# Reordering the prompt mixer's first two query blocks across TensorE, ScalarE and VectorE, with new PSUM banks for the first gate pair

A Trainium2 kernel in raw Bass, reviewed for correctness before it was run.

## The reference

~~~python
import jax, jax.numpy as jnp
from jax import lax
import numpy as np
D_MODEL = 1024
BATCH = 1
SEQ = 2048
DEPTH = 1
DEC_BATCH = 8
DEC_SEQ = 4
PAST_LEN = 4096
PAGE_SIZE = 128
N_HEADS = 8
N_KV_HEADS = 2
HEAD_DIM = 64
GROUP = N_HEADS // N_KV_HEADS
ATTN_W = N_HEADS * HEAD_DIM
KV_W = N_KV_HEADS * HEAD_DIM
WINDOW = 128
LRU_W = D_MODEL // 2
LRU_BLOCKS = 8
LRU_BW = LRU_W // LRU_BLOCKS
CONV_W = 4
LRU_C = 8.0
MIX_W = ATTN_W + LRU_W
IN_W = ATTN_W + 2 * KV_W + 2 * LRU_W
Q_END = ATTN_W
K_END = Q_END + KV_W
V_END = K_END + KV_W
X_END = V_END + LRU_W
D_FF = -(-8 * D_MODEL // (3 * 256)) * 256
EPS = 1e-6
NEG = -1e30
kernel_name = "hymba_swa_sink_rglru_decoder_step"
def _rmsnorm(x, g):
    xf = x.astype(jnp.float32)
    y = xf * lax.rsqrt(jnp.mean(xf * xf, axis=-1, keepdims=True) + EPS) * g.astype(jnp.float32)
    return y.astype(x.dtype)
def _alibi_slopes():
    return jnp.exp2(-8.0 * jnp.arange(1, N_HEADS + 1, dtype=jnp.float32) / N_HEADS)
def _sink_attend(q, kb, vb, dist, sinks):
    s = jnp.einsum('bnqkgd,bnskd->bnkgqs', q, kb).astype(jnp.float32) * (HEAD_DIM ** -0.5)
    slopes = _alibi_slopes().reshape(N_KV_HEADS, GROUP, 1, 1)
    valid = ((dist >= 0) & (dist < WINDOW))[None, :, None, None]
    distf = dist.astype(jnp.float32)[None, :, None, None]
    s = jnp.where(valid, s - slopes * distf, NEG)
    sink = sinks.astype(jnp.float32).reshape(N_KV_HEADS, GROUP, 1, 1)
    m = jnp.maximum(jnp.max(s, axis=-1, keepdims=True), sink)
    p = jnp.exp(s - m)
    p = p / (jnp.sum(p, axis=-1, keepdims=True) + jnp.exp(sink - m))
    out = jnp.einsum('bnkgqs,bnskd->bnqkgd', p.astype(vb.dtype), vb)
    B, n, Tq = out.shape[:3]
    return out.reshape(B, n * Tq, ATTN_W)
def _attn_prompt(q, k, v, sinks):
    B, T = q.shape[:2]
    nb = T // WINDOW
    qb = q.reshape(B, nb, WINDOW, N_KV_HEADS, GROUP, HEAD_DIM)
    def band(t):
        tb = t.reshape(B, nb, WINDOW, N_KV_HEADS, HEAD_DIM)
        prev = jnp.pad(tb[:, :-1], ((0, 0), (1, 0), (0, 0), (0, 0), (0, 0)))
        return jnp.concatenate([prev, tb], axis=2)
    i = jnp.arange(WINDOW)[:, None]
    j = jnp.arange(2 * WINDOW)[None, :]
    d = WINDOW + i - j
    first = (jnp.arange(nb)[:, None, None] == 0) & (j[None] < WINDOW)
    dist = jnp.where(first, -1, d[None])
    out = _sink_attend(qb, band(k), band(v), dist, sinks)
    return out, k[:, -WINDOW:], v[:, -WINDOW:]
def _attn_sample(q, k, v, ck, cv, sinks):
    T = q.shape[1]
    kall = jnp.concatenate([ck.astype(k.dtype), k], axis=1)
    vall = jnp.concatenate([cv.astype(v.dtype), v], axis=1)
    i = jnp.arange(T)[:, None]
    j = jnp.arange(WINDOW + T)[None, :]
    dist = (WINDOW + i - j)[None]
    out = _sink_attend(q[:, None], kall[:, None], vall[:, None], dist, sinks)
    return out, kall[:, -WINDOW:], vall[:, -WINDOW:]
def _causal_conv(x, prefix, w, b):
    T = x.shape[1]
    xp = jnp.concatenate([prefix.astype(x.dtype), x], axis=1)
    out = b + w[0] * xp[:, 0:T]
    for kk in range(1, CONV_W):
        out = out + w[kk] * xp[:, kk:kk + T]
    return out, xp[:, T:]
def _block_diag(x, w, b):
    B, T = x.shape[:2]
    xr = x.reshape(B, T, LRU_BLOCKS, LRU_BW)
    return jnp.einsum('btnd,nde->btne', xr, w).reshape(B, T, LRU_W) + b
def _rg_lru(x, h0, w_a, b_a, w_i, b_i, lam):
    xf = x.astype(jnp.float32)
    r = jax.nn.sigmoid(_block_diag(x, w_a, b_a).astype(jnp.float32))
    ig = jax.nn.sigmoid(_block_diag(x, w_i, b_i).astype(jnp.float32))
    log_a = -LRU_C * r * jax.nn.softplus(-lam.astype(jnp.float32))
    a = jnp.exp(log_a)
    bterm = jnp.sqrt(-jnp.expm1(2.0 * log_a)) * (ig * xf)
    def step(h, ab):
        a_t, b_t = ab
        h = a_t * h + b_t
        return h, h
    h_last, hs = lax.scan(step, h0.astype(jnp.float32), (jnp.swapaxes(a, 0, 1), jnp.swapaxes(bterm, 0, 1)))
    return jnp.swapaxes(hs, 0, 1).astype(x.dtype), h_last
def _layer(x, mode, ck, cv, conv_prefix, h0, g_mix, w_in, b_in, attn_sinks, conv_w, conv_b,
           w_a, b_a, w_i, b_i, lam, w_out, b_out, g_ffn, w_ffn_in, w_ffn_out):
    B, T, _ = x.shape
    u = _rmsnorm(x, g_mix)
    z = u @ w_in + b_in
    q, k, v, xb, yb = jnp.split(z, [Q_END, K_END, V_END, X_END], axis=-1)
    q = q.reshape(B, T, N_KV_HEADS, GROUP, HEAD_DIM)
    k = k.reshape(B, T, N_KV_HEADS, HEAD_DIM)
    v = v.reshape(B, T, N_KV_HEADS, HEAD_DIM)
    if mode == 'prompt':
        attn, nk, nv = _attn_prompt(q, k, v, attn_sinks)
    else:
        attn, nk, nv = _attn_sample(q, k, v, ck, cv, attn_sinks)
    xc, nconv = _causal_conv(xb, conv_prefix, conv_w, conv_b)
    lru, nh = _rg_lru(xc, h0, w_a, b_a, w_i, b_i, lam)
    mix = jnp.concatenate([attn, lru * jax.nn.gelu(yb)], axis=-1)
    h = x + mix @ w_out + b_out
    gate, up = jnp.split(_rmsnorm(h, g_ffn) @ w_ffn_in, [D_FF], axis=-1)
    y = h + (jax.nn.silu(gate) * up) @ w_ffn_out
    return y, nk, nv, nconv, nh
def setup_inputs(seed: int = 0) -> dict:
    key = jax.random.key(seed)
    ks = jax.random.split(key, 23)
    def nrm(k, shape, scale):
        return jax.random.normal(k, shape, jnp.float32) * scale
    u = jax.random.uniform(ks[16], (DEPTH, LRU_W), jnp.float32, minval=0.9, maxval=0.999)
    return {
        'x_prompt': nrm(ks[0], (BATCH, SEQ, D_MODEL), 1.0),
        'x_sample': nrm(ks[1], (DEC_BATCH, DEC_SEQ, D_MODEL), 1.0),
        'cache_k': nrm(ks[2], (DEPTH, DEC_BATCH, WINDOW, N_KV_HEADS, HEAD_DIM), 1.0),
        'cache_v': nrm(ks[3], (DEPTH, DEC_BATCH, WINDOW, N_KV_HEADS, HEAD_DIM), 1.0),
        'state_conv': nrm(ks[4], (DEPTH, DEC_BATCH, CONV_W - 1, LRU_W), 1.0),
        'state_h': nrm(ks[5], (DEPTH, DEC_BATCH, LRU_W), 0.5),
        'g_mix': 1.0 + nrm(ks[6], (DEPTH, D_MODEL), 0.02),
        'w_in': nrm(ks[7], (DEPTH, D_MODEL, IN_W), D_MODEL ** -0.5),
        'b_in': nrm(ks[8], (DEPTH, IN_W), 0.02),
        'attn_sinks': nrm(ks[9], (DEPTH, N_HEADS), 0.5),
        'conv_w': nrm(ks[10], (DEPTH, CONV_W, LRU_W), CONV_W ** -0.5),
        'conv_b': nrm(ks[11], (DEPTH, LRU_W), 0.02),
        'w_a': nrm(ks[12], (DEPTH, LRU_BLOCKS, LRU_BW, LRU_BW), LRU_BW ** -0.5),
        'b_a': nrm(ks[13], (DEPTH, LRU_W), 0.02),
        'w_i': nrm(ks[14], (DEPTH, LRU_BLOCKS, LRU_BW, LRU_BW), LRU_BW ** -0.5),
        'b_i': nrm(ks[15], (DEPTH, LRU_W), 0.02),
        'lam': jnp.log(u) - jnp.log1p(-u),
        'w_out': nrm(ks[17], (DEPTH, MIX_W, D_MODEL), MIX_W ** -0.5),
        'b_out': nrm(ks[18], (DEPTH, D_MODEL), 0.02),
        'g_ffn': 1.0 + nrm(ks[19], (DEPTH, D_MODEL), 0.02),
        'w_ffn_in': nrm(ks[20], (DEPTH, D_MODEL, 2 * D_FF), D_MODEL ** -0.5),
        'w_ffn_out': nrm(ks[21], (DEPTH, D_FF, D_MODEL), D_FF ** -0.5),
        'g_final': 1.0 + nrm(ks[22], (D_MODEL,), 0.02),
    }
def reference(x_prompt, x_sample, cache_k, cache_v, state_conv, state_h, g_mix, w_in, b_in,
              attn_sinks, conv_w, conv_b, w_a, b_a, w_i, b_i, lam, w_out, b_out, g_ffn,
              w_ffn_in, w_ffn_out, g_final):
    yp, ys = x_prompt, x_sample
    pk, pv, pc, ph, sk, sv, sc, sh = [], [], [], [], [], [], [], []
    conv0 = jnp.zeros((x_prompt.shape[0], CONV_W - 1, LRU_W), x_prompt.dtype)
    h_zero = jnp.zeros((x_prompt.shape[0], LRU_W), jnp.float32)
    for l in range(DEPTH):
        lp = (g_mix[l], w_in[l], b_in[l], attn_sinks[l], conv_w[l], conv_b[l], w_a[l], b_a[l],
              w_i[l], b_i[l], lam[l], w_out[l], b_out[l], g_ffn[l], w_ffn_in[l], w_ffn_out[l])
        yp, k1, v1, c1, h1 = _layer(yp, 'prompt', None, None, conv0, h_zero, *lp)
        ys, k2, v2, c2, h2 = _layer(ys, 'sample', cache_k[l], cache_v[l], state_conv[l], state_h[l], *lp)
        pk.append(k1); pv.append(v1); pc.append(c1); ph.append(h1)
        sk.append(k2); sv.append(v2); sc.append(c2); sh.append(h2)
    y_prompt = _rmsnorm(yp, g_final)
    y_sample = _rmsnorm(ys, g_final)
    return (y_prompt, y_sample,
            jnp.stack(pk), jnp.stack(pv), jnp.stack(pc), jnp.stack(ph),
            jnp.stack(sk), jnp.stack(sv), jnp.stack(sc), jnp.stack(sh))
_drawn_inputs = setup_inputs
def setup_inputs(seed=0):
    import zlib
    import numpy as np
    out = dict(_drawn_inputs(seed))
    spreads = {}
    factors = {'attn_sinks': 3.665,
     'b_a': 8.0,
     'b_i': 7.953,
     'b_out': 2.689,
     'g_ffn': 3.973,
     'g_final': 2.824}
    for name, (base, spread) in spreads.items():
        noise = np.random.default_rng([zlib.crc32(name.encode()), seed]).standard_normal(out[name].shape)
        drawn = base * np.exp(spread * noise) if base else spread * noise
        out[name] = __import__('jax').numpy.asarray(drawn.astype(out[name].dtype))
    for name, factor in factors.items():
        out[name] = (out[name] * factor).astype(out[name].dtype)
    return out
~~~

## The kernel before

This version passed the check below.

Parts that the change does not touch are left out, as marked.

~~~python
import concourse.bass as bass
from concourse import mybir
from contextlib import ExitStack
F32 = mybir.dt.float32
F32R = mybir.dt.float32r
ALU = mybir.AluOpType
ACT = mybir.ActivationFunctionType
P = 128
WINDOW = 128
HEAD = 64
EPS = 1e-6
GELU_K = 0.7978845608028654
GELU_C = 0.044715
CONV_W = 4
RING = 3
RAW = 2
def branch_order(n):
    order = [("x", 0)]
    for c in range(1, n):
        order += [("x", c), ("y", c - 1)]
    return order + [("y", n - 1)]
class Signal:
    def __init__(self, sem, per_block, step=1, primed=True):
        self.sem, self.per, self.step, self.primed = sem, per_block, step, primed
    def prime(self, eng):
        eng.sem_inc(self.sem, self.per * self.step)
    def wait(self, eng, b, k):
        eng.wait_ge(self.sem, (b * self.per + (self.per if self.primed else 0) + k) * self.step)
    def by(self, ins):
        ins.then_inc(self.sem, self.step)
class Chain:
    def __init__(self, eng, sem):
# ... lines 33 to 41 left out
def hymba_layer(nc, x_p, x_s, cache_k, cache_v, conv_in, h_in, units, vecs, w_a, w_i, sinks_p, sinks_s,
                g_fin, ident_in, dist_in, dist_s_in, per_row,
                y_p, y_s, nk_p, nv_p, nc_p, nh_p, nk_s, nv_s, nc_s, nh_s, d_ff):
    SEQ, DM = x_p.shape[1], x_p.shape[2]
    DB, DT = x_s.shape[0], x_s.shape[1]
    NS = DB * DT
    T = 512
    NB = SEQ // T
    W = T + NS
    QB = T // WINDOW
    KT = DM // P
    NKV = 2
    LC = conv_in.shape[3] // P
    NH = sinks_p.shape[1]
    JT = NH // NKV
    NF = d_ff // P
    FCH = []
# ... lines 59 to 61 left out
    U_K, U_V = 0, 1
    U_Q = [2 + j for j in range(JT)]
    UH = 2 + JT
    ORDER = branch_order(LC)
    U_X = [UH + ORDER.index(("x", c)) for c in range(LC)]
    U_Y = [UH + ORDER.index(("y", c)) for c in range(LC)]
    UO0 = UH + 2 * LC
    U_O = [UH + 2 * LC + m for m in range(KT)]
# ... lines 70 to 74 left out
    NU = at
# ... lines 76 to 80 left out
    def chunks(wide):
        return [(0, W // 2), (W // 2, W)] if wide else [(0, T)]
    def wide_at(b, u):
        return b == 0 and u < U_O[0] or b == NB - 1 and u >= U_O[0]
    JOBS = [(b, u, c) for b in range(NB) for u in range(NU) for c in range(len(chunks(wide_at(b, u))))]
    JOB = {k: i for i, k in enumerate(JOBS)}
    def place_of(b, u, c):
        j = JOB[b, u, c]
        return j - (j > 3)
# ... lines 90 to 92 left out
    with ctx:
# ... lines 94 to 162 left out
        HH = NH // 2
# ... lines 164 to 198 left out
        SC = WINDOW + NS
# ... lines 200 to 223 left out
        bank = [ctx.enter_context(nc.psum_tensor(f"bank{i}", [P, 512], F32)) for i in range(8)]
        G = bank[0:3]
        S = bank[3:5]
        TB = bank[5:7]
        V = bank[7]
        def bank_of(b, u, c):
            return S[0] if JOB[b, u, c] == 3 else G[place_of(b, u, c) % 3]
        def sem(name):
            return ctx.enter_context(nc.semaphore(name))
# ... lines 233 to 274 left out
        NUN = 2 * QB
# ... lines 276 to 287 left out
        gates_done = Signal(sem("gates_done"), LC)
        gates_read = Signal(sem("gates_read"), LC)
        gelu_in = Signal(sem("gelu_in"), LC)
        gelu_th = Signal(sem("gelu_th"), LC)
# ... lines 292 to 314 left out
        setup_act = sem("setup_act")
        setup_done = sem("setup_done")
        xs_in = sem("xs_in")
        smp_in = sem("smp_in")
# ... lines 319 to 327 left out
        VB = 0
        VG1 = VB + UH + 2 * LC
        VBO = VG1 + KT
        VG2 = VBO + KT
        VCW = VG2 + KT
        VCB = VCW + CONV_W * LC
        VBA = VCB + LC
        VBI = VBA + LC
        VLAM = VBI + LC
        VQS = VLAM + LC
        def v(i):
            return vec[:, i:i + 1]
        FIRST_BANK = [TB[0], TB[1], G[0], G[1], G[2], S[0], S[1], V]
        FIRST_DVE = (0, 2, 4, 6)
        FIRST_ACT = (1, 3, 5, 7)
        N_CONST = 10
        N_KV_OUT = 2 + 2 * DT
        N_STATE_OUT = CONV_W - 1 + 3
        def done(eng, b, u, c, wide):
            if wide and u >= 0 and c == 0:
                eng.wait_ge(gemm_half, half_no(b, u))
            else:
                gemm_done.wait(eng, b, u + 1)
        def banks_of(s):
            return TB if s % 2 else S
        def unit_done(eng, b, u):
            gemm_done.wait(eng, b, u + 1)
        def units_read(eng, b, k):
            if 0 < k <= UO0:
                read_in.wait(eng, b, k)
            else:
                freed.wait(eng, b, k - UO0 if k > 0 else k)
        X_AT = [[0, 1], [2, 3], [4, 5], [6, 7]]
        X_ALONG = len(X_AT)
        assert X_ALONG < FCH[-1]
        KEEP = UH + 2 * LC + KT
        keep = nc.dram_tensor("keep", [KEEP, 2, P, KT * P], F32, kind="Internal").ap()
        def is_kept(b, u):
            return b + u // NU >= 1 and u % NU < KEEP
        def splits_before(b, u):
            b, u = b + u // NU, u % NU
            return u if b == 0 else NU + (b - 1) * (NU - KEEP) + max(0, u - KEEP)
        def raw_landed(b, u):
            b, u = b + u // NU, u % NU
# ... lines 372 to 386 left out
        RAW_LAST = KEEP - 5
# ... lines 388 to 393 left out
        END = (0, 1, 2, QB, 3)
        END_BANKS = {0: S, 1: TB, 2: (G[0], G[1]), QB: (G[2], V), 3: S}
        END_EARLY = KT - 2
# ... lines 397 to 456 left out
        def _(pool):
# ... lines 458 to 471 left out
            nc.gpsimd.memset(ones[:, :], 1.0).then_inc(zeroed, 1)
            nc.gpsimd.memset(gates_w[:, :, :, :], 0.0).then_inc(zeroed, 1)
            nc.gpsimd.memset(kT[:, :], 0.0).then_inc(zeroed, 1)
            nc.gpsimd.memset(v_tok[:, :, :], 0.0).then_inc(zeroed, 1)
# ... lines 476 to 532 left out
        def _(pe):
# ... lines 534 to 538 left out
            def smp_by(ins):
                smp[0] += 1
                ins.then_inc(smp_pe, 1)
            def gemm(b, wide, u, hi, lo, tile_ready=None, kts=None, only=None, begins=0):
                kts = kts or list(range(kt_of[u]))
                first = kts[0] == begins
# ... lines 545 to 608 left out
            def y_stat(b, wide):
                sqy_added.wait(pe, b, KT)
                staty_done.by(row_sums(ssum_y, wide))
            def end_T(m, kts):
                pe.wait_ge(yg_ready, kts[-1] + 1)
                o = END_BANKS[m]
                for kt in kts:
                    if m < QB:
                        mm = nc.tensor.transpose(o[kt // 4][:, kt % 4 * P:(kt % 4 + 1) * P],
# ... lines 618 to 622 left out
            def last_rows(b):
                for m in (0, 1):
                    end_T(m, list(range(END_EARLY, KT - 1)))
                sqy_ready.wait(pe, b, KT)
                staty_done.by(row_sums(sq[:, 0], True, False, True))
                for m in (0, 1):
                    yT_done.by(end_T(m, [KT - 1]))
                freed.wait(pe, b, NU - UO0)
                yT_done.by(end_T(2, list(range(KT))))
                stdy_ready.wait(pe, b, 1)
                smp_by(end_T(QB, list(range(KT))))
                pe.wait_ge(end_act, 1)
                pe.wait_ge(end_dve, 1)
                yT_done.by(end_T(3, list(range(KT))))
            def y_T(b, m, o=None):
                if o is None:
# ... lines 639 to 645 left out
            def head(n, wide, b=None):
                if b is not None:
                    gemm(n, wide, U_K, x_hi, x_lo, lambda kt: xlo_ready.wait(pe, n, kt + 1))
                    gemm(n, wide, U_V, x_hi, x_lo)
                if b is not None:
                    y_stat(b, False)
                for j, u in enumerate(U_Q):
                    if b is not None:
                        y_T(b, j)
                    gemm(n, wide, u, x_hi, x_lo)
                if b is not None:
                    y_ready.wait(pe, b, QB)
                values_T(n)
            def mixers(b, last):
                def scores(s):
                    qb, jp = s // 2, s % 2
                    if s == 0:
                        read_in.wait(pe, b, U_Q[1] + 1)
                        y_ready.wait(pe, b, 0)
                    elif s == 1:
                        read_in.wait(pe, b, UH)
                        v_ready.wait(pe, b, 1)
                    elif jp == 0:
                        pTa_ready.wait(pe, b, s)
                        pTb_ready.wait(pe, b, s)
                    else:
                        gates_read.wait(pe, b, qb)
                    for g in range(NKV):
                        r = slice(g * HEAD, (g + 1) * HEAD)
                        for jj in range(2):
                            mm = nc.tensor.matmul(banks_of(s)[g][:, jj * 256:(jj + 1) * 256],
                                                  qT[r, 2 * jp + jj, qb * P:(qb + 1) * P],
                                                  kT[r, qb * P:qb * P + 2 * WINDOW], start=True, stop=True)
                    sc_done.by(mm)
                def probs_T(s):
                    p_normed.wait(pe, b, s + 1)
                    if s % 2:
                        pTa_ready.wait(pe, b, s)
                        pTb_ready.wait(pe, b, s)
                    for n in range(2 * HH):
                        mm = nc.tensor.transpose(S[n // 4][:, n % 4 * P:(n % 4 + 1) * P],
                                                 s_p[:, s % 2, n // 2, n % 2 * P:(n % 2 + 1) * P], ident[:, :])
                    pT_done.by(mm)
                def attend(s):
                    qb, jp = s // 2, s % 2
                    pTa_ready.wait(pe, b, s + 1)
                    pTb_ready.wait(pe, b, s + 1)
                    if jp == 0 and qb > 0:
                        amix_ready.wait(pe, b, qb)
                    for half in range(2):
                        for g in range(NKV):
                            d = slice(g * HEAD, (g + 1) * HEAD)
                            mm = nc.tensor.matmul(V[d, 2 * jp * P:2 * (jp + 1) * P], v_tok[:, qb + half, d],
                                                  pT[:, s % 2, 4 * g + half:4 * g + half + 3:2, :],
                                                  start=(half == 0), stop=(half == 1), skip_group_check=True)
                    av_done.by(mm)
                def gates(c):
                    xc_ready.wait(pe, b, c + 1)
                    sc_read.wait(pe, b, 2 * c + 2)
                    for n in range(2):
                        mm = nc.tensor.matmul(TB[n][:, :], gates_w[:, n, c, :], xc[:, c % 2, :],
                                              start=True, stop=True)
                    gates_done.by(mm)
                for qb in range(QB):
                    s0, s1 = 2 * qb, 2 * qb + 1
                    u0, u1 = UH + s0, UH + s1
                    wide = wide_at(b, u0)
                    if wide:
                        cuts = [3, KT, KT] if qb == 0 else [0, 3, 4]
                    else:
                        cuts = [5, 7, KT] if qb == 0 else [2, 5, 6]
                    tiles = [list(range(i, j)) for i, j in zip([0] + cuts, cuts + [KT])]
                    scores(s0)
                    if qb:
                        scores(s1)
                        attend(s0 - 2)
                        attend(s0 - 1)
                    if wide:
                        gemm(b, wide, u0, x_hi, x_lo, None, None, 0)
                    else:
                        gemm(b, wide, u0, x_hi, x_lo, None, list(range(KT // 2)))
                    if qb == 0:
                        scores(s1)
                    if wide:
                        gemm(b, wide, u0, x_hi, x_lo, None, None, 1)
                        gemm(b, wide, u1, x_hi, x_lo, None, None, 0)
                    else:
                        gemm(b, wide, u0, x_hi, x_lo, None, list(range(KT // 2, KT)))
                    for between, kts in zip((None, lambda: probs_T(s0), lambda: gates(qb), lambda: probs_T(s1)), tiles):
                        if between:
                            between()
                        if kts:
                            gemm(b, wide, u1, x_hi, x_lo, None, kts, 1 if wide else None)
                def mix_ready(kt):
                    if kt >= KT - LC:
                        lmix_ready.wait(pe, b, kt - (KT - LC) + 1)
                    else:
                        amix_ready.wait(pe, b, QB)
                def part(m, kts, c=0):
                    gemm(b, last, U_O[m], a_hi, a_lo, mix_ready, kts, c, KT - LC if kts else 0)
                ahead = [(0, 0), (0, 1), (1, 0)] if last else [(0, 0), (1, 0), (2, 0)]
                recurrent = list(range(KT - LC, KT))
                if last:
                    pe.wait_ge(smp_dve, SMP_DVE_MIX)
                part(0, recurrent[:2])
                part(ahead[1][0], recurrent[:2], ahead[1][1])
                attend(NUN - 2)
                attend(NUN - 1)
                part(ahead[2][0], recurrent[:2], ahead[2][1])
                for m, c in ahead:
                    part(m, recurrent[2:3], c)
                for m, c in ahead:
                    part(m, list(range(KT - LC)), c)
                for m, c in ahead:
                    part(m, recurrent[3:], c)
                if last:
                    part(1, None, 1)
                for u in U_O[2 if last else 3:]:
                    gemm(b, last, u, a_hi, a_lo)
            def sample_load():
                rinvh_ready.wait(pe, 0, 1)
                gates_read.wait(pe, 0, LC)
                pe.wait_ge(smp_in, 16 * 7)
                for bb in range(DB):
# ... lines 770 to 772 left out
                R = CONV_W * DB
# ... lines 774 to 844 left out
            def ffn(b, last):
                f0 = 0
                for ci, nf in enumerate(FCH):
                    for f, (ug, uu) in enumerate(U_IN[ci]):
                        first = ci == 0 and f == 0
                        gemm(b, last, ug, x_hi, x_lo,
                             (lambda kt: hlo_ready.wait(pe, b, kt + 1)) if first else None, None,
                             0 if first else None)
                        if first:
# ... lines 854 to 873 left out
                    for m, u in enumerate(U_OUT[ci]):
                        end = last and ci == len(FCH) - 1
                        ready = (lambda kt, f0=f0: act_ready.wait(pe, b, f0 + kt + 1)) if m == 0 else None
                        if end and m == KT - 1:
                            gemm(b, last, u, a_hi, a_lo, None, None, 0)
# ... lines 879 to 890 left out
                    f0 += nf
            def first_rows(m, kts):
                for kt in kts:
                    mm = nc.tensor.transpose(FIRST_BANK[kt][:, m * P:(m + 1) * P],
# ... lines 895 to 926 left out
            pe.wait_ge(const_in, 16 * N_CONST)
            read_in.wait(pe, 0, UH)
            for b in range(NB - 1):
                mixers(b, False)
# ... lines 931 to 936 left out
        def _(act):
# ... lines 938 to 947 left out
            A = nc.scalar.activation
# ... lines 949 to 989 left out
            def x_normed(n, wide, kt):
                w = W if wide else T
                xn_ready.wait(act, n, kt + 1)
                xhi_ready.by(A(x_hi[:, kt, 0:w], x_n[kt % 4][:, 0:w], ACT.Copy))
            def h_tile(b, wide, m):
                w = W if wide else T
                units_read(act, b, U_O[m] + 1)
                sqh_added.wait(act, b, m)
                sqh_ready.by(A(sq[:, 0, 0:w], hT[:, m, 0:w], ACT.Square))
                hhi_ready.by(A(x_hi[:, m, 0:w], hT[:, m, 0:w], ACT.Copy, scale=v(VG2 + m)))
            def y_tile(b, wide, m):
                w = W if wide else T
                if wide and m == KT - 1:
                    sqy_added.wait(act, b, m)
                    act.wait_ge(freed_half, U_OUT[-1][m] - UO0 + 1)
                    A(sq[:, 0, 0:W // 2], hT[:, m, 0:W // 2], ACT.Square)
                    A(yg[:, m, 0:W // 2], hT[:, m, 0:W // 2], ACT.Copy, scale=gcol[:, m:m + 1])
                    units_read(act, b, U_OUT[-1][m] + 1)
                    sqy_ready.by(A(sq[:, 0, W // 2:W], hT[:, m, W // 2:W], ACT.Square))
                    A(yg[:, m, W // 2:W], hT[:, m, W // 2:W], ACT.Copy, scale=gcol[:, m:m + 1]).then_inc(yg_ready, 1)
                    return
                units_read(act, b, U_OUT[-1][m] + 1)
                sqy_added.wait(act, b, m)
                sqy_ready.by(A(sq[:, 0, 0:w], hT[:, m, 0:w], ACT.Square))
                if wide:
                    A(yg[:, m, :], hT[:, m, :], ACT.Copy, scale=gcol[:, m:m + 1]).then_inc(yg_ready, 1)
            def y_rms(b, wide):
                staty_done.wait(act, b, 1)
# ... lines 1018 to 1021 left out
            def head(n, wide, b=None):
                def value(src, c0, c1):
                    if c1 > T:
                        A(vT_s[:, :], src[:, T - c0:W - c0], ACT.Identity, bias=v(VB + U_V))
                    return A(vT[:, c0:min(c1, T)], src[:, 0:min(c1, T) - c0], ACT.Identity, bias=v(VB + U_V))
                k_moved.wait(act, n, 1)
                read_unit(n, wide, U_K, biased(U_K, lambda c0, c1: kT[:, WINDOW + c0:WINDOW + c1]))
                split(n, U_K + RING)
                read_unit(n, wide, U_V, value)
# ... lines 1031 to 1033 left out
                for j, u in enumerate(U_Q):
                    read_unit(n, wide, u, lambda src, c0, c1: A(
                        qT[:, j, c0:c1], src, ACT.Identity, bias=qb_t[:, j:j + 1], scale=v(VQS + j)))
                    split(n, u + RING)
                    if b is not None:
                        y_store(b, j, y_tok[:, j % 2, :])
                if n == NB - 1:
                    smp_by(A(a_hi[:, :, T:W], mixs[:, :, :], ACT.Copy))
            def mixers(b, last):
                for o in y_out:
                    o.wait(act, b, 0)
                def exps(s):
                    sc_read.wait(act, b, s + 1)
                    for hh in range(HH):
                        A(s_p[:, s % 2, hh, :], s_p[:, s % 2, hh, :], ACT.Exp, bias=nm[:, s % 2, hh:hh + 1],
                          accum_out=rs[:, s % 2, hh:hh + 1])
                    p_ready.by(A(es[:, s % 2, :], sd[:, s % 2, :], ACT.Exp))
                def probs_T(s):
                    pT_done.wait(act, b, s + 1)
                    av_done.wait(act, b, s - 1)
                    pTa_ready.by(A(pT[:, s % 2, 0:4, :], S[0][:, :].rearrange("p (n q) -> p n q", n=4), ACT.Copy))
                def lru_gates(c):
                    gates_done.wait(act, b, c + 1)
                    lmix_f.wait(act, b, c)
                    chain.link(A(ra[:, :], TB[0][:, :], ACT.Tanh, bias=lru_c[:, 0, c:c + 1], scale=0.5))
                    gates_read.by(A(ii[:, :], TB[1][:, :], ACT.Tanh, bias=lru_c[:, 1, c:c + 1], scale=0.5))
                def lru_decay(c, between=None):
                    chain.link(A(qq[:, :], ra[:, :], ACT.Tanh, bias=lru_c[:, 3, c:c + 1], scale=lru_c[:, 3, c:c + 1]))
                    chain.link(A(ra[:, :], ra[:, :], ACT.Exp, bias=lru_c[:, 2, c:c + 1], scale=lru_c[:, 2, c:c + 1]))
                    if between:
                        between()
                    lru_exp.by(A(om[:, :], ra[:, :], ACT.Square))
                def lru_root(c):
                    lru_m.wait(act, b, c + 1)
                    lru_sqrt.by(A(qq[:, :], qq[:, :], ACT.Sqrt, scale=0.25))
                def gelu_tanh(c):
                    gelu_in.wait(act, b, c + 1)
                    gelu_th.by(A(gl[:, c % 2, :], gl[:, c % 2, :], ACT.Tanh))
                def lru_hi(c):
                    lmix_f.wait(act, b, c + 1)
                    lmix_hi.by(A(a_hi[:, KT - LC + c, 0:T], gl[:, c % 2, :], ACT.Copy, scale=0.5))
                def attn_hi(qb):
                    av_done.wait(act, b, 2 * qb + 2)
                    amix_hi.by(A(a_hi[:, 0:4, qb * P:(qb + 1) * P],
                                 V[:, :].rearrange("p (c q) -> p c q", c=4), ACT.Copy))
                def read_branch(s):
                    kind, c = ORDER[s]
                    u = UH + s
                    if kind == "x":
                        xc_ready.wait(act, b, c - 1)
                        read_unit(b, wide_at(b, u), u, biased(u, lambda c0, c1: xb[:, c % 2, CONV_W - 1 + c0:CONV_W - 1 + c1]))
                    else:
                        def branch(src, c0, c1):
                            A(yb[:, c % 2, c0:c1], src, ACT.Identity, bias=v(VB + u))
                            d = min(c1, T)
                            return A(gl[:, c % 2, c0:d], src[:, 0:d - c0], ACT.Square, bias=v(VB + u))
                        lmix_ready.wait(act, b, c - 1)
                        read_unit(b, wide_at(b, u), u, branch)
                    split(b, u + RING)
                for qb in range(QB):
                    s0, s1 = 2 * qb, 2 * qb + 1
                    exps(s0)
                    if qb:
                        attn_hi(qb - 1)
                    exps(s1)
                    if qb:
                        lru_root(qb - 1)
                    read_branch(s0)
                    probs_T(s0)
                    if qb:
                        gelu_tanh(qb - 1)
                    if b == 0 and qb == 0:
                        act.wait_ge(setup_done, 3)
                    lru_gates(qb)
                    if qb:
                        lru_hi(qb - 1)
                    if qb == QB - 1:
                        lru_decay(qb, lambda: probs_T(s1))
                    else:
                        probs_T(s1)
                        lru_decay(qb)
                    read_branch(s1)
                gelu_tanh(LC - 1)
                attn_hi(QB - 1)
                lru_root(LC - 1)
                lru_hi(LC - 1)
                for m, u in enumerate(U_O):
                    if m < KT - 2:
                        split(b, u + RING)
                    h_tile(b, last, m)
                    if m >= KT - 2:
                        split(b, u + RING)
            def sample_exps():
                act.wait_ge(smp_dve, SMP_DVE_S)
                for g in range(NKV):
                    A(s_s[:, g, :], s_s[:, g, :], ACT.Exp, bias=mx_s[:, 1, g:g + 1], accum_out=mx_s[:, 2, g:g + 1])
                smp_by(A(mx_s[:, 3, :], mx_s[:, 4, :], ACT.Exp))
            def sample_gates():
                act.wait_ge(smp_pe, 6)
                for n in range(2):
                    for c in range(LC):
                        ins = A(l_s[n][:, c, :], S[n][:, c * NS:(c + 1) * NS], ACT.Tanh,
                                bias=lru_c[:, n, c:c + 1], scale=0.5)
                smp_by(ins)
            def sample_decay():
                act.wait_ge(smp_act, 2)
                for c in range(LC):
                    A(l_s[3][:, c, :], l_s[0][:, c, :], ACT.Exp, bias=lru_c[:, 2, c:c + 1], scale=lru_c[:, 2, c:c + 1])
                    ins = A(l_s[2][:, c, :], l_s[0][:, c, :], ACT.Tanh, bias=lru_c[:, 3, c:c + 1],
                            scale=lru_c[:, 3, c:c + 1])
                smp_by(ins)
            def sample_gelu():
                act.wait_ge(smp_dve, SMP_DVE_GI)
                chain.link(A(l_s[4][:, :, :], l_s[4][:, :, :], ACT.Tanh))
            def sample_root():
                act.wait_ge(smp_dve, SMP_DVE_M)
                smp_by(A(l_s[2][:, :, :], l_s[2][:, :, :], ACT.Sqrt, scale=0.25))
            sample_at = {2: (sample_exps,), 6: (sample_gates, sample_decay, sample_gelu), 7: (sample_root,)}
            def next_rows(b, f):
# ... lines 1153 to 1155 left out
                if f == X_ALONG - 2:
                    x_stat(b + 1)
                elif f == X_ALONG:
                    x_keep(b + 1, False)
            def ffn(b, last):
                w = W if last else T
                f0 = 0
                for ci, nf in enumerate(FCH):
                    for f, (ug, uu) in enumerate(U_IN[ci]):
# ... lines 1165 to 1176 left out
                        units_read(act, b, ug + 1)
                        gate_tanh.by(A(th[:, 0:w], gt[:, 0:w], ACT.Tanh, scale=0.5))
                        split(b, uu + RING, last)
                        act_f.wait(act, b, n + 1)
# ... lines 1181 to 1226 left out
            split(0, 2)
            act.wait_ge(setup_done, 2)
            A(set_t[:, 1, :], set_t[:, 0, :], ACT.Exp, scale=-1.0).then_inc(setup_act, 1)
            head(0, True)
            chain.restart()
# ... lines 1232 to 1241 left out
            for n, m in enumerate(END):
                o = END_BANKS[m][0]
                if m < QB:
                    yT_done.wait(act, b, m + 1)
                    A(x_tok[:, m, 0:512], o[:, :], ACT.Copy, scale=rstd_t[:, m:m + 1]).then_inc(end_act, 1)
                else:
                    act.wait_ge(state_out, 16 * N_STATE_OUT)
                    act.wait_ge(smp_pe, 9)
                    A(y_tok[0:NS, 0, 0:512], o[0:NS, :], ACT.Copy, scale=rstd_t[0:NS, m:m + 1]).then_inc(end_act, 1)
        @block.vector
        def _(dve):
# ... lines 1253 to 1261 left out
            TT = nc.vector.tensor_tensor
            TS = nc.vector.tensor_scalar
            STT = nc.vector.scalar_tensor_tensor
# ... lines 1265 to 1334 left out
            def decay_setup():
# ... lines 1336 to 1351 left out
                TS(lru_c[:, 0, :], vec[:, VBA:VBA + LC], 0.5, None, ALU.mult)
                TS(lru_c[:, 1, :], vec[:, VBI:VBI + LC], 0.5, None, ALU.mult).then_inc(setup_done, 1)
            def y_rstd(b, wide):
                stdy_ready.wait(dve, b, 1)
# ... lines 1356 to 1381 left out
            def mixers(b, last):
                def softmax_1(s):
                    qb, jp = s // 2, s % 2
                    sc_done.wait(dve, b, s + 1)
# ... lines 1386 to 1397 left out
                    sc_read.by(TT(sd[:, s % 2, :].rearrange("p (g j) -> p g j", g=NKV), sk,
                                  nm[:, s % 2, :].rearrange("p (g j) -> p g j", g=NKV), ALU.add))
                def softmax_2(s):
                    qb, jp = s // 2, s % 2
                    p_ready.wait(dve, b, s + 1)
                    link(TT(es[:, s % 2, :], es[:, s % 2, :], rs[:, s % 2, :], ALU.add))
                    ro = rec[:, qb % 2, :].rearrange("p (g j) -> p g j", g=NKV)[:, :, 2 * jp:2 * jp + 2]
                    rec_ready.by(nc.vector.reciprocal(ro, es[:, s % 2, :].rearrange("p (g j) -> p g j", g=NKV)))
                def probs_T(s):
                    pT_done.wait(dve, b, s + 1)
                    av_done.wait(dve, b, s - 1)
                    pTb_ready.by(nc.vector.tensor_copy(pT[:, s % 2, 4:8, :],
                                                       S[1][:, :].rearrange("p (n q) -> p n q", n=4)))
                def conv(c):
                    read_in.wait(dve, b, U_X[c] + 1)
                    xi = xb[:, c % 2, :]
                    link(nc.vector.tensor_copy(xi[:, 0:CONV_W - 1], x_prev[:, c, :]))
                    nc.vector.tensor_copy(x_prev[:, c, :], xi[:, T:T + CONV_W - 1])
                    o = xc[:, c % 2, :]
                    lmix_f.wait(dve, b, c - 1)
                    link(TS(o, xi[:, 0:T], v(VCW + c), v(VCB + c), ALU.mult, ALU.add))
                    link(STT(out=o, in0=xi[:, 1:1 + T], scalar=v(VCW + LC + c), in1=o, op0=ALU.mult, op1=ALU.add))
                def conv_end(c):
                    xi, o = xb[:, c % 2, :], xc[:, c % 2, :]
                    for k in range(2, CONV_W):
                        ins = STT(out=o, in0=xi[:, k:k + T], scalar=v(VCW + k * LC + c), in1=o,
# ... lines 1424 to 1429 left out
                    xc_ready.by(ins)
                def gelu_arg(c):
                    read_in.wait(dve, b, U_Y[c] + 1)
                    g = gl[:, c % 2, :]
# ... lines 1434 to 1436 left out
                    gelu_in.by(TT(g, yb[:, c % 2, 0:T], g, ALU.mult))
                def lru_square(c):
                    lru_exp.wait(dve, b, c + 1)
                    STT(out=ii[:, :], in0=ii[:, :], scalar=1.0, in1=xc[:, c % 2, :], op0=ALU.add, op1=ALU.mult)
                    lru_m.by(STT(out=qq[:, :], in0=om[:, :], scalar=1.0, in1=qq[:, :], op0=ALU.add, op1=ALU.mult))
                def lru_input(c):
                    lru_sqrt.wait(dve, b, c + 1)
                    link(TT(ii[:, :], ii[:, :], qq[:, :], ALU.mult))
                def lru_scan(c):
                    link(nc.vector.tensor_tensor_scan(om[:, :], ra[:, :], ii[:, :], h_prev[:, c:c + 1],
                                                      ALU.mult, ALU.add))
                    link(nc.vector.tensor_copy(h_prev[:, c:c + 1], om[:, T - 1:T]))
                def lru_mix(c):
                    g = gl[:, c % 2, :]
                    gelu_th.wait(dve, b, c + 1)
                    link(STT(out=g, in0=g, scalar=1.0, in1=om[:, :], op0=ALU.add, op1=ALU.mult))
                    lmix_f.by(TT(g, yb[:, c % 2, 0:T], g, ALU.mult))
                def lru_lo(c):
                    lmix_hi.wait(dve, b, c + 1)
                    lmix_ready.by(STT(out=a_lo[:, KT - LC + c, 0:T], in0=gl[:, c % 2, :], scalar=0.5,
                                      in1=a_hi[:, KT - LC + c, 0:T], op0=ALU.mult, op1=ALU.subtract))
                def attn_lo(qb):
                    amix_hi.wait(dve, b, qb + 1)
                    amix_ready.by(TT(a_lo[:, 0:4, qb * P:(qb + 1) * P],
                                     V[:, :].rearrange("p (c q) -> p c q", c=4),
                                     a_hi[:, 0:4, qb * P:(qb + 1) * P], ALU.subtract))
                for qb in range(QB):
                    s0, s1 = 2 * qb, 2 * qb + 1
                    softmax_1(s0)
                    if qb == 0:
                        softmax_2(s0)
                    softmax_1(s1)
                    if qb:
                        softmax_2(s0)
                        split(b, UH + s0 - 1 + RING)
                        lru_square(qb - 1)
                    conv(qb)
                    softmax_2(s1)
                    conv_end(qb)
                    if qb:
                        gelu_arg(qb - 1)
                        lru_input(qb - 1)
                        lru_scan(qb - 1)
                    probs_T(s0)
                    if qb:
                        lru_mix(qb - 1)
                        attn_lo(qb - 1)
                    split(b, UH + s0 + RING)
                    probs_T(s1)
                    if qb:
                        lru_lo(qb - 1)
                gelu_arg(LC - 1)
                split(b, UH + NUN - 1 + RING)
                lru_square(LC - 1)
                attn_lo(QB - 1)
                lru_input(LC - 1)
                lru_scan(LC - 1)
                lru_mix(LC - 1)
                lru_lo(LC - 1)
                if last:
                    nc.vector.tensor_copy(outc_p[:, :, 0:CONV_W - 1], x_prev[:, :, :])
                    by(nc.vector.tensor_copy(outc_p[:, :, CONV_W - 1], h_prev[:, :]), SMP_DVE_OUTQ)
                    dve.wait_ge(kv_out, 16 * N_KV_OUT)
                for m, u in enumerate(U_O):
                    evacuate(b, last, u, lambda src, c0, c1: STT(
                        out=hT[:, m, c0:c1], in0=src, scalar=v(VBO + m), in1=xT[:, m, c0:c1],
                        op0=ALU.add, op1=ALU.add))
                    if m < KT - 2:
                        split(b, u + RING)
# ... lines 1506 to 1518 left out
            def sample_q():
                link(nc.vector.memset(q_d[:, :, :], 0.0))
                R = DT * JT
# ... lines 1522 to 1679 left out
            split(0, 2)
            TT(qb_t[:, :], vec[:, VB + U_Q[0]:VB + UH], vec[:, VQS:VQS + JT], ALU.mult).then_inc(setup_done, 1)
            link(TS(set_t[:, 5, :], lam, -1.0, None, ALU.mult))
            TT(set_t[:, 0, :], set_t[:, 5, :], lam, ALU.max).then_inc(setup_done, 1)
            dve.wait_ge(zeroed, 7)
            head(0, True)
# ... lines 1686 to 1711 left out
def kernel(x_prompt, x_sample, cache_k, cache_v, state_conv, state_h, g_mix, w_in, b_in, attn_sinks, conv_w,
# ... lines 1713 to 1717 left out
    A = {k: np.asarray(v) for k, v in dict(
        x_prompt=x_prompt, x_sample=x_sample, cache_k=cache_k, cache_v=cache_v, state_conv=state_conv,
        state_h=state_h, w_a=w_a, w_i=w_i).items()}
    DM = A["x_prompt"].shape[2]
    SEQ = A["x_prompt"].shape[1]
    DB, DT = A["x_sample"].shape[:2]
    KT = DM // P
    wi, wo = np.asarray(w_in)[0], np.asarray(w_out)[0]
    fi, fo = np.asarray(w_ffn_in)[0], np.asarray(w_ffn_out)[0]
    FF = fo.shape[0]
    NF = FF // P
    sinks = np.asarray(attn_sinks)[0]
    NH = sinks.shape[0]
    JT = NH // 2
    QE = NH * HEAD
    KE, VE = QE + 2 * HEAD, QE + 4 * HEAD
    LRU = A["state_h"].shape[2]
    LC = LRU // P
# ... lines 1736 to 1761 left out
    A["units"] = np.stack(packed)
    def tiles(a):
        a = np.asarray(a)
        return a.reshape(-1, P).T
# ... lines 1766 to 1778 left out
    FAR = -1e30 * 2.0 ** NH
# ... lines 1780 to 1797 left out
    for name in order:
        a = np.ascontiguousarray(A[name])
        arrays[f"in_{name}"] = a
        args.append(nc.dram_tensor(f"in_{name}", a.shape, mybir.dt.from_np(a.dtype), kind="ExternalInput").ap())
    for name, shape in outs:
        args.append(nc.dram_tensor(f"out_{name}", shape, F32, kind="ExternalOutput").ap())
# ... lines 1804 to 1807 left out
~~~

## The change

The change shortens the start of each block's mixer phase. The convolution and gates of the first recurrent channel tile run as soon as their projection is read, and the transpose of the second score unit moves into the next query block, where it and that unit's attention now run under the projection. To free the TB banks for the next scores, the first gate pair goes to V and to the G bank that the projection then running does not use. A `unit` helper places mixer steps between the k-tiles of a projection, in both the one-chunk and the two-chunk form.

~~~diff
--- before.py
+++ after.py
@@ -349,8 +349,10 @@
             else:
                 gemm_done.wait(eng, b, u + 1)
         def banks_of(s):
             return TB if s % 2 else S
+        def gate_banks(b, c):
+            return TB if c else (V, G[(place_of(b, UH + 1, 0) + 2) % 3])
         def unit_done(eng, b, u):
             gemm_done.wait(eng, b, u + 1)
         def units_read(eng, b, k):
             if 0 < k <= UO0:
@@ -665,10 +667,12 @@
                     elif s == 1:
                         read_in.wait(pe, b, UH)
                         v_ready.wait(pe, b, 1)
                     elif jp == 0:
-                        pTa_ready.wait(pe, b, s)
-                        pTb_ready.wait(pe, b, s)
+                        pTa_ready.wait(pe, b, s if qb > 1 else 1)
+                        pTb_ready.wait(pe, b, s if qb > 1 else 1)
+                    elif qb == 1:
+                        sc_read.wait(pe, b, 2)
                     else:
                         gates_read.wait(pe, b, qb)
                     for g in range(NKV):
                         r = slice(g * HEAD, (g + 1) * HEAD)
@@ -678,11 +682,13 @@
                                                   kT[r, qb * P:qb * P + 2 * WINDOW], start=True, stop=True)
                     sc_done.by(mm)
                 def probs_T(s):
                     p_normed.wait(pe, b, s + 1)
-                    if s % 2:
+                    if s:
                         pTa_ready.wait(pe, b, s)
                         pTb_ready.wait(pe, b, s)
+                    if s == 1:
+                        sc_read.wait(pe, b, 3)
                     for n in range(2 * HH):
                         mm = nc.tensor.transpose(S[n // 4][:, n % 4 * P:(n % 4 + 1) * P],
                                                  s_p[:, s % 2, n // 2, n % 2 * P:(n % 2 + 1) * P], ident[:, :])
                     pT_done.by(mm)
@@ -691,8 +697,10 @@
                     pTa_ready.wait(pe, b, s + 1)
                     pTb_ready.wait(pe, b, s + 1)
                     if jp == 0 and qb > 0:
                         amix_ready.wait(pe, b, qb)
+                    if s == 0:
+                        gates_read.wait(pe, b, 1)
                     for half in range(2):
                         for g in range(NKV):
                             d = slice(g * HEAD, (g + 1) * HEAD)
                             mm = nc.tensor.matmul(V[d, 2 * jp * P:2 * (jp + 1) * P], v_tok[:, qb + half, d],
@@ -700,43 +708,42 @@
                                                   start=(half == 0), stop=(half == 1), skip_group_check=True)
                     av_done.by(mm)
                 def gates(c):
                     xc_ready.wait(pe, b, c + 1)
-                    sc_read.wait(pe, b, 2 * c + 2)
+                    if c:
+                        sc_read.wait(pe, b, 2 * c + 2)
                     for n in range(2):
-                        mm = nc.tensor.matmul(TB[n][:, :], gates_w[:, n, c, :], xc[:, c % 2, :],
+                        mm = nc.tensor.matmul(gate_banks(b, c)[n][:, :], gates_w[:, n, c, :], xc[:, c % 2, :],
                                               start=True, stop=True)
                     gates_done.by(mm)
+                def unit(s, *steps):
+                    wide = wide_at(b, UH + s)
+                    if wide:
+                        gemm(b, wide, UH + s, x_hi, x_lo, None, None, 0)
+                    at = 0
+                    for step in (*steps, KT):
+                        if callable(step):
+                            step()
+                        elif step > at:
+                            gemm(b, wide, UH + s, x_hi, x_lo, None, list(range(at, step)), 1 if wide else None)
+                            at = step
                 for qb in range(QB):
                     s0, s1 = 2 * qb, 2 * qb + 1
-                    u0, u1 = UH + s0, UH + s1
-                    wide = wide_at(b, u0)
-                    if wide:
-                        cuts = [3, KT, KT] if qb == 0 else [0, 3, 4]
+                    early = 2 if wide_at(b, UH + s0) else 0
+                    scores(s0)
+                    if qb == 0:
+                        unit(s0)
+                        scores(s1)
+                        unit(s1, 5 - early, lambda: gates(0), 7 - early, lambda: probs_T(0))
+                        continue
+                    scores(s1)
+                    if qb == 1:
+                        unit(s0, 4 - 2 * early, lambda: probs_T(1), 6 - early, lambda: attend(0), lambda: attend(1))
                     else:
-                        cuts = [5, 7, KT] if qb == 0 else [2, 5, 6]
-                    tiles = [list(range(i, j)) for i, j in zip([0] + cuts, cuts + [KT])]
-                    scores(s0)
-                    if qb:
-                        scores(s1)
                         attend(s0 - 2)
                         attend(s0 - 1)
-                    if wide:
-                        gemm(b, wide, u0, x_hi, x_lo, None, None, 0)
-                    else:
-                        gemm(b, wide, u0, x_hi, x_lo, None, list(range(KT // 2)))
-                    if qb == 0:
-                        scores(s1)
-                    if wide:
-                        gemm(b, wide, u0, x_hi, x_lo, None, None, 1)
-                        gemm(b, wide, u1, x_hi, x_lo, None, None, 0)
-                    else:
-                        gemm(b, wide, u0, x_hi, x_lo, None, list(range(KT // 2, KT)))
-                    for between, kts in zip((None, lambda: probs_T(s0), lambda: gates(qb), lambda: probs_T(s1)), tiles):
-                        if between:
-                            between()
-                        if kts:
-                            gemm(b, wide, u1, x_hi, x_lo, None, kts, 1 if wide else None)
+                        unit(s0)
+                    unit(s1, 2 - early, lambda: probs_T(s0), 5 - early, lambda: gates(qb), 6 - early, lambda: probs_T(s1))
                 def mix_ready(kt):
                     if kt >= KT - LC:
                         lmix_ready.wait(pe, b, kt - (KT - LC) + 1)
                     else:
@@ -1054,10 +1061,11 @@
                     pTa_ready.by(A(pT[:, s % 2, 0:4, :], S[0][:, :].rearrange("p (n q) -> p n q", n=4), ACT.Copy))
                 def lru_gates(c):
                     gates_done.wait(act, b, c + 1)
                     lmix_f.wait(act, b, c)
-                    chain.link(A(ra[:, :], TB[0][:, :], ACT.Tanh, bias=lru_c[:, 0, c:c + 1], scale=0.5))
-                    gates_read.by(A(ii[:, :], TB[1][:, :], ACT.Tanh, bias=lru_c[:, 1, c:c + 1], scale=0.5))
+                    src = gate_banks(b, c)
+                    chain.link(A(ra[:, :], src[0][:, :], ACT.Tanh, bias=lru_c[:, 0, c:c + 1], scale=0.5))
+                    gates_read.by(A(ii[:, :], src[1][:, :], ACT.Tanh, bias=lru_c[:, 1, c:c + 1], scale=0.5))
                 def lru_decay(c, between=None):
                     chain.link(A(qq[:, :], ra[:, :], ACT.Tanh, bias=lru_c[:, 3, c:c + 1], scale=lru_c[:, 3, c:c + 1]))
                     chain.link(A(ra[:, :], ra[:, :], ACT.Exp, bias=lru_c[:, 2, c:c + 1], scale=lru_c[:, 2, c:c + 1]))
                     if between:
@@ -1092,26 +1100,37 @@
                     split(b, u + RING)
                 for qb in range(QB):
                     s0, s1 = 2 * qb, 2 * qb + 1
                     exps(s0)
-                    if qb:
+                    if qb == 0:
+                        read_branch(s0)
+                        exps(s1)
+                        probs_T(s0)
+                        if b == 0:
+                            act.wait_ge(setup_done, 3)
+                        lru_gates(0)
+                        lru_decay(0)
+                        read_branch(s1)
+                        continue
+                    if qb == 1:
+                        probs_T(1)
+                        lru_root(0)
+                        attn_hi(0)
+                        exps(s1)
+                    else:
                         attn_hi(qb - 1)
-                    exps(s1)
-                    if qb:
+                        exps(s1)
                         lru_root(qb - 1)
                     read_branch(s0)
                     probs_T(s0)
-                    if qb:
-                        gelu_tanh(qb - 1)
-                    if b == 0 and qb == 0:
-                        act.wait_ge(setup_done, 3)
+                    gelu_tanh(qb - 1)
                     lru_gates(qb)
-                    if qb:
+                    if qb == QB - 1:
                         lru_hi(qb - 1)
-                    if qb == QB - 1:
                         lru_decay(qb, lambda: probs_T(s1))
                     else:
                         probs_T(s1)
+                        lru_hi(qb - 1)
                         lru_decay(qb)
                     read_branch(s1)
                 gelu_tanh(LC - 1)
                 attn_hi(QB - 1)
@@ -1464,28 +1483,38 @@
                     s0, s1 = 2 * qb, 2 * qb + 1
                     softmax_1(s0)
                     if qb == 0:
                         softmax_2(s0)
-                    softmax_1(s1)
-                    if qb:
+                        conv(0)
+                        conv_end(0)
+                        softmax_1(s1)
+                        softmax_2(s1)
+                        probs_T(s0)
+                        split(b, UH + s0 + RING)
+                        continue
+                    if qb == 1:
+                        lru_square(0)
+                        softmax_2(s0)
+                        probs_T(1)
+                        softmax_1(s1)
+                        split(b, UH + s0 - 1 + RING)
+                    else:
+                        softmax_1(s1)
                         softmax_2(s0)
                         split(b, UH + s0 - 1 + RING)
                         lru_square(qb - 1)
                     conv(qb)
                     softmax_2(s1)
                     conv_end(qb)
-                    if qb:
-                        gelu_arg(qb - 1)
-                        lru_input(qb - 1)
-                        lru_scan(qb - 1)
+                    gelu_arg(qb - 1)
+                    lru_input(qb - 1)
+                    lru_scan(qb - 1)
                     probs_T(s0)
-                    if qb:
-                        lru_mix(qb - 1)
-                        attn_lo(qb - 1)
+                    lru_mix(qb - 1)
+                    attn_lo(qb - 1)
+                    probs_T(s1)
                     split(b, UH + s0 + RING)
-                    probs_T(s1)
-                    if qb:
-                        lru_lo(qb - 1)
+                    lru_lo(qb - 1)
                 gelu_arg(LC - 1)
                 split(b, UH + NUN - 1 + RING)
                 lru_square(LC - 1)
                 attn_lo(QB - 1)
~~~

## The check

The check is the build for the chip, then a run in the instruction-level simulator with its race detector on. The run must end, and the outputs must be finite and agree with the reference within bounds. The ways it can end:

A. it passes
B. a data race: two accesses to the same memory (SBUF, PSUM or DRAM) that nothing orders, a PSUM bank conflict among them
C. a semaphore race: a wait that different increments can meet, or an increment or clear that is not ordered with a wait and can change what the wait sees
D. deadlock or hang: instructions wait on each other for ever, whether the build finds the cycle, the simulator stops, or the run times out
E. NaN or inf turns up in an output or on the way
F. wrong values: finite, but they differ from the reference by more than the check allows
G. a read of memory that was never written or still holds another tile's data, or an access out of bounds
H. the build refuses the kernel: no space, an operand or instruction that the hardware rules do not allow, or a check of the builder such as low-precision accumulation
I. the chip stops the program with an error

## The review, before the run

**S banks.**
- `scores(2)` now waits for `pTa_ready`/`pTb_ready` 1. Only `probs_T(0)` sits in S by then, so this is enough.
- `probs_T(1)` overwrites scores 2 and waits `sc_read.wait(pe, b, 3)`.
- `probs_T(2)` follows `probs_T(1)` in S; `if s:` now makes it wait for both copies.
- From `qb` 2 on, the old count `s` applies. Safe.

**TB banks.**
- `scores(3)` waits `sc_read` 2, the only TB reader left now that gates 0 has moved out.
- `gates(1)` waits `sc_read` 4, and `scores(5)` waits `gates_read` 2. Safe.

**SBUF reuse.**
- `scores(3)` now precedes `probs_T(1)` on TensorE, so `sc_done` 4 no longer protects `s_p[:, 1]`. VectorE runs `probs_T(1)`, with its `pT_done` 2 wait, before `softmax_1(s1)`, which closes it.
- `pT` is held by `av_done.wait(…, s - 1)`.
- `ra`, `ii`, `qq` and `om` are held by `lmix_f`; `nm`, `rs` and `es` by `p_ready` and `sc_read`.

**Deadlock.** The engine orders for `qb` 0 and 1 resolve.
- `attend(1)` needs `pTa`/`pTb` 2. Both are issued before `attn_hi(0)` and `softmax_1(3)`.
- `lru_root(0)` needs `lru_square(0)`, which now comes early.
- The weight splits keep their order within the ring of three.
- Increments per block are unchanged.

**V.**
- `gates(0)` follows `scores(1)`, which waits `v_ready`. It also waits `xc_ready` 1, which VectorE sends after seeing ScalarE's branch read.
- The next writer, `attend(0)`, waits `gates_read` 1. Safe.

**The G bank of gate 0 deserves the least trust.** It is `G[(place_of(b, UH + 1, 0) + 2) % 3]`. Let p be the place of (UH+1, 0).

*Blocks 1–3, one chunk per unit.* UH is p−1, UH+1 is p, UH+2 is p+1 and UH+3 is p+2. The gate bank is the one UH left, and its next writer is UH+3. That projection follows `attend(0)` and its `gates_read` wait in TensorE order. Safe.

*Block 0, two chunks per unit.*
- (UH, 1) is job 13, place 12, `G[0]`.
- (UH+1, 0) is job 14, place 13, `G[1]`. (UH+1, 1) is place 14, `G[2]`.
- The gate bank is 15 % 3, so `G[0]`.
- (UH+2, 0) is job 16, place 15, also `G[0]`. The next projection's first chunk therefore lands on the gate result.

For `qb == 1`, `unit(2, …)` opens with `gemm(b, wide, UH + s, x_hi, x_lo, None, None, 0)`. This comes before any step, hence before `attend(0)`, the only new wait on `gates_read`. After `gates(0)`, the visible TensorE waits are:
- `p_normed` 1;
- `pTa_ready`/`pTb_ready` 1;
- `sc_read` 2.

ScalarE signals `pTa_ready` 1 in `probs_T(s0)`, before `lru_gates(0)`. The VectorE signals depend on `exps`, not on the gates.

The old `gates_read` wait in `scores(3)` would have covered this, but the `elif qb == 1` branch replaces it with `sc_read`.

The body of `gemm` is hidden. Its bank wait should be for the job three places back, (UH, 1), so `read_in` UH+1. ScalarE raises that in `read_branch(s0)`, also before the gates. The UH+2 weights were split in `head`, so they order nothing either.

ScalarE's second Tanh, from `src[1]` into `ii`, therefore reads `G[0]` with nothing ordering it before TensorE's start=True write. The two score groups may separate them in time, but that is no ordering. The PSUM page of the Trainium skill says such a same-bank overlap is not arbitrated and returns wrong data.

Only a more conservative hidden wait, for UH+1 to be read in full, would save it. `read_branch(s1)` does follow the gates on ScalarE. Such a wait would stall chunk 0 needlessly, so it is unlikely.

**Numerics, shapes and legality.** The gate operands are unchanged, each [128, 512] output fills one bank, and the groups start and stop alone.

A 0.15, B 0.76, C 0.01, D 0.03, E 0.01, F 0.02, G 0.01, H 0.01, I 0.00

Forecast: B.

## The result

The version failed with a data race.

~~~text
PsumBankConflict: PSUM bank conflict (core 0): PE WRITE(bank0) and the earlier Activation READ(bank0) both use PSUM bank 0, partitions 0-31, and nothing orders them: the earlier instruction is Activation instruction #63 and engine PE is only synchronized with Activation instructions through #61. Two engines may not access one 2048-byte PSUM bank within the same 32-partition quadrant at the same time, reads included and whether or not their bytes overlap (here partitions 0-127 on Activation and 0-127 on PE): the bank is one single-ported RAM per partition and the hardware does not arbitrate. On trn2 the NEFF runs to completion and NRT reports TRAINIUM_NC_ERROR_TYPE_PSUM_COLLISION (NRT_EXEC_COMPLETED_WITH_ERR, code 1004), a colliding read can return corrupted data and a colliding Activation or DVE write is mostly dropped; measured for every pairing of a PE write, an Activation read or write and a DVE read or write in one block, clean across quadrants and across banks. Order the two with a semaphore wait, or put them on different banks. (neuron-cc's scheduler fences such pairs, in a pass concourse does not run; Tile serializes the accesses to each PSUM bank.)
Prior Instruction I-14598 : ACT Activation wait:S[act_chain]>=1 out=[dt.float32@ii_113_set:[[512, 128], [1, 512]]] in=[dt.float32@bank0_set:[[512, 128], [1, 512]], dt.float32@lru_c_75_set+4:[[16, 128], [1, 1]], 0.5, 0] func=ActivationFunctionType.Tanh  update:S[gates_read]++1
Current Instruction I-1861 :  PE Matmult wait:S[read_in]>=21 out=[dt.float32@bank0_set:[[512, 128], [1, 272]]] in=[dt.float32r@x_hi_58_set:[[4352, 128], [1, 272]], dt.float32r@w_hi_51_set+2048:[[3072, 128], [1, 128]]] start_tensor_calc=True stop_tensor_calc=False tile_size=(128, 128) tile_position=(0, 0) 
~~~

## The repair

A later version passed the same check. Against the failing version:

~~~diff
--- before.py
+++ after.py
@@ -731,18 +731,20 @@
                     early = 2 if wide_at(b, UH + s0) else 0
                     scores(s0)
                     if qb == 0:
                         unit(s0)
                         scores(s1)
                         unit(s1, 5 - early, lambda: gates(0), 7 - early, lambda: probs_T(0))
                         continue
                     scores(s1)
                     if qb == 1:
+                        if wide_at(b, UH + s0):
+                            gates_read.wait(pe, b, 1)
                         unit(s0, 4 - 2 * early, lambda: probs_T(1), 6 - early, lambda: attend(0), lambda: attend(1))
                     else:
                         attend(s0 - 2)
                         attend(s0 - 1)
                         unit(s0)
                     unit(s1, 2 - early, lambda: probs_T(s0), 5 - early, lambda: gates(qb), 6 - early, lambda: probs_T(s1))
                 def mix_ready(kt):
                     if kt >= KT - LC:
                         lmix_ready.wait(pe, b, kt - (KT - LC) + 1)
~~~

## Why

The fault is the choice of bank for the first gate pair in the block where projections are cut in two, together with a missing wait before the next projection.

The bank comes from `return TB if c else (V, G[(place_of(b, UH + 1, 0) + 2) % 3])`. With `JT` 4 and `LC` 4, `UH` is 6 and `UO0` is 14. In block 0, units below `U_O[0]` are wide, so each takes two jobs, and `place_of` subtracts one once the job number exceeds 3.
- (0, 6, 1) is job 13, place 12, `G[0]`.
- (0, 7, 0) is job 14, place 13, `G[1]`; (0, 7, 1) is place 14, `G[2]`.
- The gate bank is (13 + 2) % 3 = 0, so `G[0]`, which is bank 0.
- (0, 8, 0) is job 16, place 15, also `G[0]`.

The gate bank is indeed the one that unit 7 does not use. It is also the first bank that unit 8 takes. With one job per unit the same formula names the bank that UH left, and its next user is UH+3. That projection comes after `attend(0)` and its `gates_read.wait(pe, b, 1)`.

In the wide form, `unit(s0, ...)` at `qb == 1` first runs `gemm(b, wide, UH + s, x_hi, x_lo, None, None, 0)`, before any step and so before `attend(0)`. The wait that `scores(3)` used to make on `gates_read` had become `sc_read.wait(pe, b, 2)`. That suffices for TB, but it no longer orders TensorE after the gate reads.

The tool message matches part by part.
- The prior instruction is the Tanh into `ii` from `bank0`, the second Tanh of `lru_gates`, which raises `gates_read`.
- The current one is a matmul into `bank0` with 272 columns, half of `W` = 544. It has `start_tensor_calc=True` and reads `x_hi` from its start, so it is the first k-tile of a wide chunk.
- Its wait is `S[read_in]>=21`. If `read_in` takes 14 increments per block and is primed (its definition is left out), that is 14 + 7: unit 6 has been read. This is the bank's previous projection.
- The weight offset of 2048 is the third of three 1024-element slots, which fits unit 8.

ScalarE reads unit 6 in `read_branch(s0)`, before the gates, so that wait does not cover the Tanh. TensorE is synchronized through Activation #61, and the Tanh is #63. If waits carry no number of their own, #61 is the copy that raises `pTa_ready` in `probs_T(0)` and #62 is the first Tanh. That fits the `pTa_ready` wait in `scores(2)`, although the numbering is inferred.

The repair adds `if wide_at(b, UH + s0):` and `gates_read.wait(pe, b, 1)` in front of `unit(s0, ...)`. The second Tanh raises `gates_read`, so TensorE starts unit 8 only after the read of bank 0 has completed. This orders the two real accesses, so it is a cure and not a way around the checker. The condition leaves narrow blocks without an early stall; they are covered by the wait in `attend(0)`. ScalarE reaches `lru_gates(0)` without needing unit 8, so the wait closes no cycle, and the later version passed. Neither added line is unrelated to the fault.

The evidence does not show whether the two accesses overlapped in simulated time. The report states only that nothing orders them. The body of `gemm` is left out, and its bank wait is known here only from the tool message.

## On a chip

Yes, it could do harm whenever the timing lets the two meet: the PSUM page of the Trainium skill says the hardware does not arbitrate such an overlap, a colliding read mostly gets wrong data, and the run ends with status 1004. By the code alone, a matmul that lands before the Tanh would also replace part of the gate's pre-activation with projection sums. Whether the two score groups in between always leave ScalarE enough time is not shown.

## The review in hindsight

The review chose B and named the exact pair. The deciding step was to work the bank formula out for both projection forms: "The gate bank is 15 % 3, so `G[0]`" and "(UH+2, 0) is job 16, place 15, also `G[0]`." The narrow form alone would have looked safe.

It then listed each visible TensorE wait after `gates(0)` and set it against ScalarE's order. It found that `pTa_ready` 1 and the read of unit UH both come before `lru_gates(0)`. Its guess for the hidden wait, "`read_in` UH+1", is the 21 in the tool message. It also saw that the old `gates_read` wait in `scores(3)` would have covered this and was gone.

It kept apart time between accesses and order between them: "The two score groups may separate them in time, but that is no ordering." There is no real flaw in the chain. The doubt left for a more conservative hidden wait was fair, since `gemm` is left out.

## What to carry to other kernels

When a temporary result borrows a bank from a rotating set, compute the bank's next owner for every form of the rotation, such as one job per unit and two. A bank that the running unit does not use may be the first one that the next unit takes. When a wait is narrowed because its own buffer has moved, check what else it ordered, and put a wait on the moved buffer's reader before its next writer in program order. A wait for the previous user of the rotation need not cover the borrower.
